# A change to a kernel

A Trainium2 kernel in raw Bass. Each change is traced through the code before it is run; then its result is given, and at the end why.

## The inputs

From the reference program:

~~~python
D_MODEL = 1024
BATCH = 1
SEQ = 256
DEPTH = 2
PLE_DIM = 256
D_MIX = D_MODEL
CONV_WIDTH = D_MIX // 4
CONV_GROUPS = 4
CONV_KERNEL = 31
SSD_WIDTH = D_MIX // 2
SSD_HEADDIM = 64
SSD_HEADS = SSD_WIDTH // SSD_HEADDIM
SSD_NGROUPS = 2
SSD_STATE = 128
SSD_CONV = 4
SSD_CHUNK = 128
MLA_HEADS = 4
MLA_NOPE_DIM = 64
MLA_ROPE_DIM = 32
MLA_V_DIM = D_MIX // 4 // MLA_HEADS
MLA_WIDTH = MLA_HEADS * MLA_V_DIM
MLA_Q_RANK = D_MODEL // 4
MLA_KV_RANK = D_MODEL // 8
ROPE_BASE = 10000.0
Q_BLOCK = 128
D_FF = 7 * D_MODEL // 2
N_EXPERTS = 8
TOP_K = 2
MOE_BLOCK = 128
N_DENSE = (DEPTH + 1) // 2
N_MOE = DEPTH // 2
CONV_IN = 2 * CONV_WIDTH
SSD_XBC = SSD_WIDTH + 2 * SSD_NGROUPS * SSD_STATE
IN_COLS = CONV_IN + SSD_WIDTH + SSD_XBC + SSD_HEADS + MLA_Q_RANK + MLA_KV_RANK + MLA_ROPE_DIM
RMS_EPS = 1e-6
LN_EPS = 1e-5
kernel_name = 'hybrid_conv_ssd_mla_moe_ple_trunk'
~~~

The reference program's inputs, by name, type and shape:

~~~text
x: float32 [1, 256, 1024]
p: float32 [2, 1, 256, 256]
positions: int32 [1, 256]
attn_norm_g: float32 [2, 1024]
w_in: float32 [2, 1024, 2472]
conv_dw_w: float32 [2, 31, 256]
conv_dw_b: float32 [2, 256]
conv_ln_g: float32 [2, 256]
conv_ln_b: float32 [2, 256]
ssd_conv_w: float32 [2, 4, 1024]
ssd_conv_b: float32 [2, 1024]
ssd_dt_bias: float32 [2, 8]
ssd_a_log: float32 [2, 8]
ssd_d: float32 [2, 8]
ssd_norm_g: float32 [2, 512]
mla_q_norm_g: float32 [2, 256]
mla_w_uq: float32 [2, 256, 384]
mla_kv_norm_g: float32 [2, 128]
mla_w_ukv: float32 [2, 128, 512]
w_out: float32 [2, 1024, 1024]
ffn_norm_g: float32 [2, 1024]
dense_w_gate: float32 [1, 1024, 3584]
dense_w_up: float32 [1, 1024, 3584]
dense_w_down: float32 [1, 3584, 1024]
moe_router: float32 [1, 1024, 8]
moe_w_gate: float32 [1, 8, 1024, 3584]
moe_w_up: float32 [1, 8, 1024, 3584]
moe_w_down: float32 [1, 8, 3584, 1024]
ple_norm_g: float32 [2, 1024]
ple_w_gate: float32 [2, 1024, 1024]
ple_w_proj: float32 [2, 256, 1024]
final_norm_g: float32 [1024]
~~~

## The kernel

This version passes the check below. Parts that the changes do not touch are left out, as marked.

~~~python
from contextlib import ExitStack
import numpy as np
import concourse.bass as bass
from concourse import mybir
F32 = mybir.dt.float32
F32R = mybir.dt.float32r
I32 = mybir.dt.int32
U32 = mybir.dt.uint32
ALU = mybir.AluOpType
ACT = mybir.ActivationFunctionType
AX = mybir.AxisListType
P = 128
D = 1024
KT = D // P
SEQ = 256
NT = SEQ // P
# ... lines 17 to 19 left out
CK = 31
# ... lines 21 to 25 left out
SCONV = 4
# ... lines 27 to 33 left out
QD = NOPE + ROPE
# ... lines 35 to 42 left out
LN_EPS = 1e-5
C_CONV, C_Z, C_XBC = 0, 2 * CONVW, 2 * CONVW + SSDW
C_SM = C_XBC + XBC
# ... lines 46 to 52 stand in the diff
HALF_K = KT // 2
OUT_ORDER = (3, 1, 2, 0)
EXPERT_UNITS = 6 * NCB
# ... lines 56 to 65 left out
def layout(parts):
    at, out = 0, {}
    for name, n in parts:
        out[name] = at
        at += n
    return out, at
CONST_PARTS = [("ident", P), ("tri", P), ("ones", P), ("group", P), ("iota", P), ("mask", 2 * P), ("inv", HR)]
LAYER_PARTS = [("g_attn", KT), ("g_ffn", KT), ("g_ple", KT), ("cw", 2 * CK), ("cb", 2), ("lng", 2), ("lnb", 2),
# ... lines 74 to 77 left out
def trunk(nc, params, x, p, positions, w_in, w_uq, w_ukv, w_out, dense_g, dense_u, dense_d, router,
          moe_g, moe_u, moe_d, ple_g, ple_p, final_g, out):
    with ExitStack() as ctx:
        def sb(name, n, dt=F32):
            return ctx.enter_context(nc.sbuf_tensor(name, [P, n], dt))
        def sem(name):
            return ctx.enter_context(nc.semaphore(name))
        def shared(name, n, over, n_over):
            at = -(-nc.sbuf_base // 32) * 32
            buf = sb(name, n)
            return buf, nc.alloc_sbuf_tensor_at(over, [P, n_over], F32R, offset=at)
# ... lines 89 to 91 left out
        h_b = sb("h", NT * D)
        xs_b = sb("xs", NT * D)
        xT_b, xT_r = shared("xT", 2 * NT * D, "xT_parts", 2 * NT * D)
# ... lines 95 to 99 left out
        rt = sb("rt", KT * NE)
        rt_r = sb("rt_parts", 2 * KT * NE, F32R)
# ... lines 102 to 104 left out
        tinyi = sb("tinyi", 2 * 8, U32)
        route = sb("route", 6 * NE)
        order = sb("order", 1 + 4 * PAIRS, I32)
# ... lines 108 to 114 stand in the diff
            return par[:, CONST_AT[name]:CONST_AT[name] + n]
        def lp(L, name, i=0, n=1):
            a = CONST_N + L * LAYER_N + LAYER_AT[name] + i
            return par[:, a:a + n]
        ident, tri, ones, group, iota = (const(n) for n in ("ident", "tri", "ones", "group", "iota"))
        mask = const("mask", 2 * P)
        class View:
            def __init__(self, buf, at, end):
                self.buf, self.at, self.end = buf, at, end
            def __call__(self, n):
                a, self.at = self.at, self.at + n
                assert self.at <= self.end, (self.at, self.end)
                return self.buf[:, a:a + n]
        va = View(arena_a, 0, FKT * SEQ)
        cpad = va(2 * (CK - 1 + SEQ)).rearrange("p (m s) -> p m s", m=2)
# ... lines 130 to 142 left out
        sm_f = vb(NT * SMW)
        sm = sm_f.rearrange("p (t c) -> p t c", t=NT)
# ... lines 145 to 160 left out
        prT = [prT_f[:, 0:MH * P].rearrange("p (h b q) -> p h b q", h=MH, b=1),
               prT_f[:, MH * P:].rearrange("p (h b q) -> p h b q", h=MH, b=2)]
        YW = SSDW + MH * VD
# ... lines 164 to 169 stand in the diff
        dhs = xs_b[:, NT * FB:].rearrange("p (t c) -> p t c", t=NT)
        xg_hi = arena_b_r[:, 0:KT * P].rearrange("p (k s) -> p k s", k=KT)
        xg_lo = arena_b_r[:, KT * P:2 * KT * P].rearrange("p (k s) -> p k s", k=KT)
        vf = View(arena_b, 2 * KT * P, B_SIZE)
# ... lines 174 to 177 left out
        heavy_y = vf(D)
# ... lines 179 to 182 left out
        xl = xT_r[:, 0:KT * 3 * LIGHT].rearrange("p (k r s) -> p k r s", k=KT, r=3)
        xl_hi_lo = [xl[:, kt, 0:2, :].rearrange("p r s -> p (r s)") for kt in range(KT)]
        xl_lo_hi = [xl[:, kt, 1:3, :].rearrange("p r s -> p (r s)") for kt in range(KT)]
        vx = View(xT_b, KT * 3 * LIGHT, 2 * NT * D)
        sgT, hx = vx(8 * LIGHT), vx(8 * LIGHT)
        fold = vx(LIGHT)
        ysb, selgT_f = (heavy_y, vx(D)), (heavy_selgT, vx(NT * P))
# ... lines 190 to 196 left out
        gfin = arena_a[:, 4 * SEQ:4 * SEQ + D]
        wq = wq_b[:, :].rearrange("p (k n) -> p k n", k=2)
        rt_v = rt[:, :].rearrange("p (k n) -> p k n", k=KT)
        rt_hi = rt_r[:, 0:KT * NE].rearrange("p (k n) -> p k n", k=KT)
        rt_lo = rt_r[:, KT * NE:].rearrange("p (k n) -> p k n", k=KT)
# ... lines 202 to 229 left out
        place, key = (hs_f[:, ranked_at + i * NE:ranked_at + i * NE + NE] for i in (6, 7))
# ... lines 231 to 234 left out
        loaded = [sem(f"loaded{s}") for s in range(SLOTS)]
        hi_ready, lo_ready, unit_used = sem("hi_ready"), sem("lo_ready"), sem("unit_used")
        x_hi_ready, y_hi_ready, conv_hi_ready, h_hi_ready, p_hi_ready, rt_ready = (sem(n) for n in (
            "x_hi_ready", "y_hi_ready", "conv_hi_ready", "h_hi_ready", "p_hi_ready", "rt_ready"))
        moe_x_hi, moe_h_hi = sem("moe_x_hi"), sem("moe_h_hi")
        params_in, pos_in, wsmall_in = (sem(n) for n in ("params_in", "pos_in", "wsmall_in"))
        x_in = [sem(f"x_in{t}") for t in range(NT)]
        ptok_in, gfin_in, out_ready, out_done = (sem(n) for n in ("ptok_in", "gfin_in", "out_ready", "out_done"))
        table_in, eps_ready = sem("table_in"), sem("eps_ready")
        h_ready, sumsq, ms_ready, rms_ready, xs_ready = (sem(n) for n in (
            "h_ready", "sumsq", "ms_ready", "rms_ready", "xs_ready"))
        conv_ready, csq_ready, chn_ready = (sem(n) for n in (
            "conv_ready", "csq_ready", "chn_ready"))
        (xtap_ready, xbc_ready, pads_ready) = (sem(n) for n in ("xtap_ready", "xbc_ready", "pads_ready"))
        (dtn_ready, dte_ready, dtu_ready, dtl_ready, nega_ready, adt_ready, acsd_ready, ea_ready,
         dec_ready, mix_ready, xdd_ready, ygz_ready, gss_ready, grm_ready, ytok_ready) = (
             sem(n) for n in ("dtn_ready", "dte_ready", "dtu_ready", "dtl_ready", "nega_ready", "adt_ready",
                              "acsd_ready", "ea_ready", "dec_ready", "mix_ready", "xdd_ready",
                              "ygz_ready", "gss_ready", "grm_ready", "ytok_ready"))
        (lss_ready, lrm_ready, qk_ready, score_ready, prob_ready, yT_ready) = (
            sem(n) for n in ("lss_ready", "lrm_ready", "qk_ready", "score_ready",
                             "prob_ready", "yT_ready"))
        (chosen_ready, dv_ready, ev_ready, flag_ready, sel_ready, selg_ready) = (sem(n) for n in (
# ... lines 258 to 263 stand in the diff
                self.free = [sem(f"free{b}") for b in range(8)]
                self.count = [0] * 8
                self.uses = {}
# ... lines 267 to 274 left out
            def filled(self, eng, name):
                b, n = self.uses[name]
                eng.wait_ge(self.full[b], n)
                return psum[:, b, :]
            def is_free(self, name):
                return self.free[self.uses[name][0]]
# ... lines 281 to 283 left out
        banks = Banks()
        g_full, g_free, u_full, u_free = (sem(n) for n in ("g_full", "g_free", "u_full", "u_free"))
        sgT_ready, uT_full, hx_ready = (sem(n) for n in ("sgT_ready", "uT_full", "hx_ready"))
        selgT_full, selgT_ready, gain_diag = (sem(n) for n in ("selgT_full", "selgT_ready", "gain_diag"))
        hT_full, hT_free, d_full, ysb_ready, sc_full, sc_free, xg_full, xg_free, consts_ready = (sem(n) for n in (
# ... lines 289 to 308 left out
        def by_cols(w, c0, n=SEQ):
            return [(w.rearrange("(k p) n -> p k n", p=P)[:, :, c0:c0 + n], KT, n)]
# ... lines 311 to 313 left out
        def whole_rows(w, i):
            return [(w.rearrange("(k p) n -> p k n", p=P)[:, 2 * i:2 * i + 2, :], 2, D)]
        def layer_front(L):
            wi, wo = w_in[L], w_out[L]
            return (sum((by_cols(wi, C_CONV + SEQ * i) for i in range(2)), []) + by_rows(wi, C_SM, SMW)
# ... lines 319 to 334 left out
        FRONT = layer_front(0)
        NF = len(FRONT)
        before_moe = FRONT + [swiglu_unit(dense_g[0], dense_u[0], dense_d[0], c)
                              for c in range(EXPERT_UNITS)] + layer_ple(0) + layer_front(1)
        after_moe = layer_ple(1)
# ... lines 340 to 346 stand in the diff
        def turn(g):
            return TURN[g] if g < N0 else S0 + g - N0
        def read_out(g):
            return last_reader[g] if EXACT[g] else (lo_ready, turn(g) + 1)
# ... lines 351 to 360 left out
        def _(pe):
            mm, tr = nc.tensor.matmul, nc.tensor.transpose
            used = [0]
            def unit():
                g = len(last_reader)
                k = before_moe[g][1]
                if EXACT[g]:
# ... lines 368 to 371 left out
            def unit_done(last=None, key=None):
                if key is None:
                    used[0] += 1
                    last.then_inc(unit_used, 1)
                    last_reader.append((unit_used, used[0]))
                else:
                    b, n = banks.uses[key]
                    last_reader.append((banks.full[b], n))
            def product(o, a, b, first, final):
                mm(o, a[0], b[0], start=first, stop=False)
                mm(o, a[0], b[1], start=False, stop=False)
                return mm(o, a[1], b[0], start=False, stop=final)
            def at(parts, *index):
                return tuple(x[index] for x in parts)
            ALLP = slice(None)
            xTp, pTp = (xT_hi, xT_lo), (pT_hi, pT_lo)
            def transpose_x(key, added=None, bank0=0):
                for b in range(4):
                    o = banks.fill(pe, (key, b), bank0 + b)
                    for q in range(2):
                        for t in range(NT):
# ... lines 393 to 397 left out
                            last = mm(o[:, c:c + P], h[:, t, kt * P:kt * P + P], by, start=True, stop=True)
                    last.then_inc(banks.is_full((key, b)), 1)
                    xT_banks[b] = banks.taken((key, b))
            xT_banks = {}
# ... lines 402 to 428 stand in the diff
                        last.then_inc(banks.is_full(keys[t]), 1)
                if i:
# ... lines 431 to 443 stand in the diff
                    pe.wait_ge(*banks.taken(("sm", L, t)))
                o = banks.fill(pe, ("cqT", L), 4)
                for k in range(2):
                    for t in range(NT):
                        last = tr(o[:, k * SEQ + t * P:k * SEQ + t * P + P],
                                  sm[:, t, S_CQ + k * P:S_CQ + k * P + P], ident)
                last.then_inc(banks.is_full(("cqT", L)), 1)
                o = banks.fill(pe, ("ckvT", L), 5)
                for t in range(NT):
                    last = tr(o[:, t * P:t * P + P], sm[:, t, S_CKV:S_CKV + KVRANK], ident)
# ... lines 454 to 458 left out
                for t in range(NT):
                    key = ("q", L, t)
                    o = banks.fill(pe, key, 2 + t)
                    for k in range(2):
                        last = mm(o[:, 0:MH * QD], cqT[:, k, t * P:t * P + P], wq[:, k, :], start=k == 0, stop=k == 1)
                    last.then_inc(banks.is_full(key), 1)
                for t in range(NT):
                    o = banks.fill(pe, ("kv", L, t), 4 + t)
                    mm(o, ckvT[:, t * P:t * P + P], wkv_b[:, :], start=True, stop=True).then_inc(
# ... lines 468 to 470 left out
                half_product(zk, (6, 7), 512, 0)
# ... lines 472 to 484 left out
                mm(o[:, 2 * SH:3 * SH], ones, adt[:, 0:SH], start=True, stop=True).then_inc(
# ... lines 486 to 569 left out
                mm(o, group, cacc.rearrange("p m s -> p (m s)"), start=True, stop=True).then_inc(
# ... lines 571 to 592 left out
                mm(o, group, csq.rearrange("p m s -> p (m s)"), start=True, stop=True).then_inc(
# ... lines 594 to 597 left out
                keys = [("o", L, t, half) for t in range(NT) for half in range(2)]
# ... lines 599 to 628 left out
            def dense():
# ... lines 630 to 634 left out
                keys = [(t, half) for t in range(NT) for half in range(2)]
# ... lines 636 to 686 left out
            for L in range(DEPTH):
# ... lines 688 to 690 left out
                if L == DEPTH - 1:
                    pe.wait_ge(gain_diag, KT)
                    for half in range(2):
                        o = banks.fill(pe, ("gain", half), 7 - half)
                        mm(o, ones, heavy_y[:, half * 512:half * 512 + 512], start=True, stop=True).then_inc(
# ... lines 696 to 717 left out
            mm(o[:, 2 * NE:3 * NE], ones, chosen[:, NE:2 * NE], start=False, stop=True).then_inc(
# ... lines 719 to 900 left out
            for half in range(2):
                keys, bs = [("pg", 1, half, t) for t in range(NT)], ((4, 5), (6, 7))[half]
                for i in range(2):
                    w = after_unit(1 + 2 * half + i, HALF_K)
                    for t in range(NT):
# ... lines 906 to 911 left out
                        if i:
                            last.then_inc(banks.is_full(keys[t]), 1)
# ... lines 914 to 931 left out
        def _(sp):
# ... lines 933 to 943 left out
            def experts(i):
                for k in range(2):
                    at = i * 2 + (k + 1)
# ... lines 947 to 951 left out
                    for c in range(EXPERT_UNITS):
                        if isinstance(i, int) and i == k == 0 and c < SLOTS:
                            sp.wait_ge(*read_out(N0 + c - SLOTS))
# ... lines 955 to 971 left out
        def _(pool):
            pool.dma_start(pos_i[:, :], positions).then_inc(pos_in, 16)
            for L in range(DEPTH):
# ... lines 975 to 981 left out
                if L == DEPTH - 1:
                    pool.wait_ge(lo_ready, S0)
                    for kt in range(KT):
                        nc.gpsimd.tensor_tensor(heavy_y[:, kt * P:kt * P + P], ident,
                                                lp(L, "g_ffn", kt).to_broadcast([P, P]), ALU.mult).then_inc(gain_diag, 1)
# ... lines 987 to 989 left out
            pool.dma_start(gfin, final_g.rearrange("(a n) -> a n", a=1).to_broadcast([P, D])).then_inc(gfin_in, 16)
        @block.scalar
        def _(act):
            A = nc.scalar.activation
            def split(g, i=0, k=0, wait=None):
                act.wait_ge(loaded[g % SLOTS], landed(g, i, k))
                if wait is not None:
                    act.wait_ge(*wait)
                elif turn(g) >= SPLITS:
                    act.wait_ge(*last_reader[PARTED[turn(g) - SPLITS]])
                A(part(w_hi, g, sizes[g]), raw(g, sizes[g]), ACT.Copy).then_inc(hi_ready, 1)
# ... lines 1001 to 1019 left out
            def roots(k, quarters):
                act.wait_ge(sumsq, 4 * (k + 1))
                if k:
                    warmed()
                act.wait_ge(ms_ready, 2 * (k + 1))
                for t in range(NT):
# ... lines 1026 to 1041 stand in the diff
                    last.then_inc(x_hi_ready, 1)
            def mixers(L):
# ... lines 1044 to 1049 stand in the diff
                    A(cos_t, tr1, ACT.Sin).then_inc(trig_ready, 1)
                warm_up()
                for t in range(NT):
                    o = banks.filled(act, ("sm", L, t))
                    for i, (c0, n) in enumerate(((S_CQ, QRANK), (S_CKV, KVRANK))):
# ... lines 1055 to 1060 stand in the diff
                def take_xbc(j):
                    o = banks.filled(act, ("xbc", L, j))
                    for q in range(2):
                        m = 2 * j + q
                        A(xbcT[:, m, :], o[:, q * SEQ:q * SEQ + SEQ], ACT.Copy,
                          scale=lp(L, "sw", m * SCONV + SCONV - 1))
                    A(xpad[:, 2 * j:2 * j + 2, SCONV - 1:], o.rearrange("p (m s) -> p m s", m=2), ACT.Copy).then_inc(
# ... lines 1068 to 1070 left out
                A(nega, lp(L, "alog", 0, SH), ACT.Exp).then_inc(nega_ready, 1)
# ... lines 1072 to 1074 left out
                for k in range(2):
                    last = A(cqT[:, k, :], o[:, k * SEQ:k * SEQ + SEQ], ACT.Copy, scale=lp(L, "qg", k))
                last.then_inc(banks.is_free(("cqT", L)), 1)
                o = banks.filled(act, ("ckvT", L))
                A(ckvT, o[:, 0:SEQ], ACT.Copy, scale=lp(L, "kvg")).then_inc(banks.is_free(("ckvT", L)), 1)
# ... lines 1080 to 1083 left out
                def silu_xbc(m0, m1):
                    for m in range(m0, m1):
                        if m % 2 == 0:
                            act.wait_ge(xtap_ready, 4 * L + m // 2 + 1)
                        A(xbcT[:, m, :], xbcT[:, m, :], ACT.Silu, bias=lp(L, "sb", m)).then_inc(xbc_ready, 1)
                for t in range(NT):
                    o = banks.filled(act, ("q", L, t))
                    A(qf[:, t, :, :], o[:, 0:MH * QD].rearrange("p (h d) -> p h d", h=MH), ACT.Copy).then_inc(
                        banks.is_free(("q", L, t)), 1)
                for t in range(NT):
                    o = banks.filled(act, ("kv", L, t)).rearrange("p (h d) -> p h d", h=MH)
                    A(kf[:, t, :, 0:NOPE], o[:, :, 0:NOPE], ACT.Copy)
                    A(vs[:, t, :, :], o[:, :, NOPE:], ACT.Copy).then_inc(banks.is_free(("kv", L, t)), 1)
# ... lines 1097 to 1101 left out
                for name, buf in (("qT", qT), ("kT", kT)):
                    for t in range(NT):
                        o = banks.filled(act, (name, L, t))
                        A(buf[0:QD, :, t * P:t * P + P], o[0:QD, :].rearrange("p (h s) -> p h s", h=MH),
                          ACT.Copy).then_inc(banks.is_free((name, L, t)), 1)
                o = banks.filled(act, ("btok", L))
                A(btok.rearrange("p g n -> p (g n)"), o[:, 0:SG * SN], ACT.Copy).then_inc(
# ... lines 1109 to 1127 left out
                for j in range(3):
                    o = banks.filled(act, ("prT", L, j))
                    A(prT_f[:, j * 512:(j + 1) * 512], o, ACT.Copy).then_inc(banks.is_free(("prT", L, j)), 1)
                o = banks.filled(act, ("st", L))
                A(st, o, ACT.Copy).then_inc(banks.is_free(("st", L)), 1)
# ... lines 1133 to 1140 left out
                A(grm, gss, ACT.Sqrt, scale=SG / SSDW, bias=eps_rms).then_inc(grm_ready, 1)
# ... lines 1142 to 1144 left out
                def take_yT(j):
                    o = banks.filled(act, ("yT", L, j))
                    for q in range(2):
                        m = 2 * j + q
                        last = A(yT_hi[:, 2 + m, :], o[:, q * SEQ:q * SEQ + SEQ], ACT.Copy,
                                 scale=lp(L, "sng", m) if j < 2 else 1.0)
# ... lines 1151 to 1157 left out
                split(f + 12)
                act.wait_ge(chn_ready, L + 1)
                for m in range(2):
                    last = A(csq[:, m, :], cacc[:, m, :], ACT.Silu, scale=lp(L, "lng", m), bias=lp(L, "lnb", m))
                last.then_inc(conv_hi_ready, 1)
                act.wait_ge(conv_hi_ready, 2 * L + 1)
                A(yT_hi[:, 0:2, :], csq, ACT.Copy).then_inc(conv_hi_ready, 1)
                for i in range(13, 16 if L == 0 else 14):
                    split(f + i)
# ... lines 1167 to 1169 left out
            for L in range(DEPTH):
                f = NF + L * (N0 - NF)
                if L == 0:
# ... lines 1173 to 1179 stand in the diff
                for i in range(4):
                    square(3 * L + 1, i, o_added)
                if L == 0:
                    split(f + 2)
                take_xT(3 * L + 1, L, "g_ffn")
                roots(3 * L + 1, o_added)
                if L == 0:
                    act.wait_ge(rstd_ready, 1)
                    h_done = [(t, half, banks.taken(("d", t, half))) for t, half in quarters]
                    for c in range(EXPERT_UNITS):
                        cb = c // 4
                        if c < 4 * NCB and c % 4 == 1:
                            for t in range(NT):
# ... lines 1193 to 1195 left out
                                A(dsg[:, t, :], o, ACT.Silu, scale=rstd[:, t:t + 1]).then_inc(banks.is_free(("g", cb, t)), 1)
                        if c < EXPERT_UNITS - 1:
                            split(f + c + SPLITS)
                        if (4 < c < 4 * NCB and c % 4 == 1) or c == 4 * NCB:
                            for t in range(NT):
                                o = banks.filled(act, ("hT", cb - 1, t))
                                A(hT_hi[:, 4 * cb - 4:4 * cb, t * P:t * P + P],
                                  o.rearrange("p (k s) -> p k s", k=4), ACT.Copy).then_inc(h_hi_ready, 1)
                else:
# ... lines 1205 to 1208 left out
                    def take_heavy(i, half):
                        act.wait_ge(xg_full, xg_done(i, 0, half))
                        A(xg_hi[:, 4 * half:4 * half + 4, :],
                          psum[:, (0, 7)[half], :].rearrange("p (k s) -> p k s", k=4), ACT.Copy).then_inc(moe_x_hi, 1)
# ... lines 1213 to 1224 left out
                    def light_take(i, ch, u):
# ... lines 1226 to 1229 left out
                        A((sg_f, hs_f)[u][:, 0:n],
                          psum[:, 2 * u:2 * u + n // 512, :].rearrange("p b c -> p (b c)"), ACT.Copy).then_inc(
# ... lines 1232 to 1236 left out
                    def take_gates(i, k):
                        act.wait_ge(selgT_full, step_done(i, k))
                        A(selgT_f[k], psum[:, 7, 0:NT * P], ACT.Copy).then_inc(selgT_ready, 1)
                    def heavy_hi(i, r):
                        act.wait_ge(hT_full, hT_done(i, 0, r))
                        A(ehT_hi[:, 4 * r:4 * r + 4, :], psum[:, (4, 7)[r % 2], :].rearrange("p (k s) -> p k s", k=4),
                          ACT.Copy).then_inc(moe_h_hi, 1)
# ... lines 1244 to 1250 left out
                    def take_y(i, k):
                        for half in range(2):
                            act.wait_ge(d_full, d_done(i, k, half))
                            A(ysb[k][:, half * 512:half * 512 + 512], psum[:, 5 + half, :], ACT.Copy).then_inc(
# ... lines 1255 to 1276 left out
                    def light_step(i):
                        for c in range(EXPERT_UNITS):
# ... lines 1279 to 1294 left out
                            elif c == 38:
# ... lines 1296 to 1298 left out
                            split(N0 + c + SPLITS, i, 1, moe_reader(i, 1, c))
# ... lines 1300 to 1308 left out
                A(pT_hi, o.rearrange("p (k s) -> p k s", k=2), ACT.Copy).then_inc(p_hi_ready, 1)
                for i in range(4):
                    square(3 * L + 2, i, h_done)
                if L == 0:
                    split(f + EXPERT_UNITS + 2)
                take_xT(3 * L + 2, L, "g_ple")
# ... lines 1315 to 1320 left out
                def gates(half):
                    for t in range(NT):
                        o = banks.filled(act, ("pg", L, half, t))
                        buf = sg if half == 0 else hs
                        A(buf[:, t, :], o, ACT.Sigmoid, scale=rstd[:, t:t + 1]).then_inc(banks.is_free(("pg", L, half, t)), 1)
                f = NF + EXPERT_UNITS
                if L == 0:
                    split(f + 3)
# ... lines 1329 to 1334 stand in the diff
                    split(N0 + 4, n_iter, 0, after_reader(1, n_iter))
                    gates(0)
                    first_half_squares()
# ... lines 1338 to 1340 left out
        def _(dve):
# ... lines 1342 to 1347 left out
            def means_of(k, by_half=False):
                for t in range(NT):
                    i = t if by_half else 2 * t
                    dve.wait_ge(sumsq, 4 * k + i + 1)
                    V.tensor_scalar(ms[:, t:t + 1], ss[:, 2 * t:2 * t + 1], 1.0 / D, RMS_EPS, ALU.mult,
# ... lines 1353 to 1367 left out
            def split(g, i=0, k=0):
                dve.wait_ge(hi_ready, i * PAIR_UNITS + k * EXPERT_UNITS + turn(g) + 1)
                V.tensor_tensor(part(w_lo, g, sizes[g]), raw(g, sizes[g]), f32(part(w_hi, g, sizes[g])),
                                ALU.subtract).then_inc(lo_ready, 1)
            def rest(lo, exact, hi, gain=None):
                if gain is None:
# ... lines 1374 to 1390 stand in the diff
                        last = rest(xT_lo[:, kt, :], o[:, q * SEQ:q * SEQ + SEQ], xT_hi[:, kt, :], lp(L, gain, kt))
                    last.then_inc(banks.is_free((("n", k), b)), 1)
# ... lines 1393 to 1424 left out
            def mixers(L):
                V.memset(cpad[:, :, 0:CK - 1], 0.0)
                V.memset(xpad[:, :, 0:SCONV - 1], 0.0).then_inc(pads_ready, 1)
                dve.wait_ge(pads_ready, L + 1)
                f = L * (N0 - NF)
                def conv_taps(j0, j1):
                    for j in range(j0, j1):
                        for m in range(2):
                            src, w, o = cpad[:, m, j:j + SEQ], lp(L, "cw", m * CK + j), cacc[:, m, :]
                            if j == 0:
                                ins = V.tensor_scalar(o, src, w, lp(L, "cb", m), ALU.mult, ALU.add)
                            else:
                                ins = V.scalar_tensor_tensor(out=o, in0=src, scalar=w, in1=o, op0=ALU.mult,
                                                             op1=ALU.add)
                        if j == CK - 1:
                            ins.then_inc(conv_ready, 1)
                        else:
                            step(ins)
                def xbc_taps(j):
                    dve.wait_ge(*banks.taken(("xbc", L, j)))
                    for i in range(SCONV - 1):
                        for m in (2 * j, 2 * j + 1):
                            o = xbcT[:, m, :]
                            ins = V.scalar_tensor_tensor(out=o, in0=xpad[:, m, i:i + SEQ],
                                                         scalar=lp(L, "sw", m * SCONV + i), in1=o,
# ... lines 1450 to 1454 left out
                    angles()
                dve.wait_ge(*banks.taken(("conv", L, 1)))
                o = banks.filled(dve, ("conv", L, 0))
# ... lines 1458 to 1464 stand in the diff
                    ins = V.tensor_tensor(dtx[:, t * SH:t * SH + SH], so[t][:, 0:SH], lp(L, "dtb", 0, SH), ALU.add)
                step(ins)
                V.scalar_tensor_tensor(out=dtn, in0=dtx, scalar=-1.0, in1=dtx, op0=ALU.mult, op1=ALU.min).then_inc(
                    dtn_ready, 1)
                for t in range(NT):
                    V.tensor_copy(sm[:, t, S_KR:S_KR + ROPE], so[t][:, S_KR:S_KR + ROPE])
                dve.wait_ge(lrm_ready, L + 1)
                step(V.reciprocal(lrs, lrm))
                for t in range(NT):
                    V.tensor_scalar(sm[:, t, S_CQ:S_CQ + QRANK], so[t][:, S_CQ:S_CQ + QRANK], lrs[:, t:t + 1],
                                    None, ALU.mult)
                    V.tensor_scalar(sm[:, t, S_CKV:S_CKV + KVRANK], so[t][:, S_CKV:S_CKV + KVRANK],
                                    lrs[:, 2 + t:3 + t], None, ALU.mult).then_inc(banks.is_free(("sm", L, t)), 1)
# ... lines 1478 to 1486 stand in the diff
                dve.wait_ge(dtl_ready, L + 1)
                step(V.tensor_tensor(dtc, dtl, dtc, ALU.subtract))
# ... lines 1489 to 1500 left out
                step(rotate(sm[:, :, S_KR:S_KR + HR], sm[:, :, S_KR + HR:S_KR + ROPE], c3, s3, *tmp))
                for t in range(NT):
# ... lines 1503 to 1508 stand in the diff
                    s_ = s3[:, t:t + 1, :].to_broadcast([P, MH, HR])
                    tmp = [xdd[:, i * MH * HR:(i + 1) * MH * HR].rearrange("p (h r) -> p h r", h=MH)
                           for i in range(4)]
                    last = rotate(qf[:, t, :, NOPE:NOPE + HR], qf[:, t, :, NOPE + HR:], ct, s_, *tmp)
# ... lines 1513 to 1522 stand in the diff
                V.tensor_tensor(dst, acs[:, 2 * SH:], acs[:, 0:SH], ALU.subtract).then_inc(acsd_ready, 1)
                for t in range(NT):
                    o = banks.filled(dve, ("xtok", L, t))
                    V.tensor_tensor(heads(xd[:, t, :]), heads(o), bc(dt[:, t * SH:t * SH + SH], SHD), ALU.mult)
                    V.tensor_tensor(heads(dx[:, t, :]), heads(o), bc(lp(L, "dskip", 0, SH), SHD),
# ... lines 1528 to 1533 left out
                scale = float(QD) ** -0.5
                o = banks.filled(dve, ("sc", L, 0))
                step(V.scalar_tensor_tensor(out=sc[0], in0=heads(o, MH), scalar=scale,
# ... lines 1537 to 1541 left out
                for j in range(2):
                    o = banks.filled(dve, ("sc", L, 1 + j))
                    v = sc[1][:, 2 * j:2 * j + 2, :]
                    step(V.scalar_tensor_tensor(out=v, in0=heads(o, 2), scalar=scale,
# ... lines 1546 to 1562 left out
                for t in range(NT):
                    for g in range(SG):
                        dve.wait_ge(dec_ready, 4 * L + 2 * t + g + 1)
# ... lines 1566 to 1572 stand in the diff
                        banks.is_free(("yd", L, t)), 1)
                o = banks.filled(dve, ("yo", L))
                V.tensor_tensor(heads(xdd), heads(o), bc(ea, SHD), ALU.mult).then_inc(banks.is_free(("yo", L)), 1)
# ... lines 1576 to 1598 left out
                split(f + 11)
                def take_yT(j, n):
                    dve.wait_ge(y_hi_ready, 3 * L + n)
                    o = banks.filled(dve, ("yT", L, j))
                    for q in range(2):
                        m = 2 * j + q
                        last = rest(yT_lo[:, 2 + m, :], o[:, q * SEQ:q * SEQ + SEQ], yT_hi[:, 2 + m, :],
                                    lp(L, "sng", m) if j < 2 else None)
# ... lines 1607 to 1642 left out
            def experts():
# ... lines 1644 to 1703 left out
                for half in range(2):
# ... lines 1705 to 1709 left out
                    last.then_inc(banks.is_free(("gain", half)), 1)
# ... lines 1711 to 1729 left out
                def build_selg(i, k):
                    for t in range(NT):
                        at, gate = column(slot_of, t, i, k), column(gate_of, t, i, k)
# ... lines 1733 to 1808 left out
                def light_step(i):
                    for c in range(EXPERT_UNITS):
                        ch = c // 8
                        split(N0 + c + SPLITS, i, 1)
                        if c == 0:
                            build_selg(i, 1)
                        elif c in (3, 5, 7, 14):
                            add_back(i, (3, 5, 7, 14).index(c))
                        elif c == 9:
                            build_sel(i + 1, 0)
                        elif c in (11, 19):
                            light_gated(i, ch - 1)
                        elif c in (13, 21):
                            light_rest(i, ch - 1)
                        elif c == 27:
                            light_gated(i, NCH - 2)
                        elif c == 29:
                            light_rest(i, NCH - 2)
                        elif c == 32:
                            light_gated(i, NCH - 1)
                        elif c == 34:
                            light_rest(i, NCH - 1)
                            take_heavy(i + 1, 0)
                        elif c == 38:
# ... lines 1833 to 1843 left out
            V.memset(eps_ln, LN_EPS).then_inc(eps_ready, 1)
            dve.wait_ge(params_in, 16)
            n_iter = None
# ... lines 1847 to 1853 stand in the diff
                    split(f + 2)
                take_xT(3 * L + 1, L, "g_ffn")
                rstd_of(3 * L + 1)
                if L == 0:
# ... lines 1858 to 1860 left out
                    for c in range(EXPERT_UNITS):
                        cb = c // 4
                        if c < EXPERT_UNITS - 1:
                            split(f + c + SPLITS)
# ... lines 1865 to 1871 left out
                        if (4 < c < 4 * NCB and c % 4 == 1) or c == 4 * NCB:
                            for t in range(NT):
                                dve.wait_ge(h_hi_ready, NT * (cb - 1) + t + 1)
                                o = banks.filled(dve, ("hT", cb - 1, t))
                                w = (slice(None), slice(4 * cb - 4, 4 * cb), slice(t * P, t * P + P))
# ... lines 1877 to 1921 left out
    for L in range(DEPTH):
# ... lines 1923 to 1944 left out
~~~

## The check

Each version is built for the chip and then run in the instruction-level simulator with its race detector on. The run must end, and the outputs must be finite and agree with the reference within bounds. A version can fail by a data race, a semaphore race, a deadlock, NaN or inf, wrong values, a read of memory that it has not written, or a refusal by the build. The simulator fills memory that was never written with NaN and refuses most reads of bytes that still belong to an earlier tile.

## Change 1, to the kernel above

~~~diff
--- before.py
+++ after.py
@@ -46,7 +46,7 @@
 SMW = SH + QRANK + KVRANK + ROPE
 S_CQ, S_CKV, S_KR = SH, SH + QRANK, SH + QRANK + KVRANK
 B_SIZE = NT * SMW + 2 * NT * SSDW + 2 * NT * MH * QD + NT * MH * VD + 2 * MH * SEQ + 3 * SEQ
-IN_UNITS = 10
+RAW_IN = (0, 6, 7, 8, 9)
 SLOTS = 7
 UNIT = 2048
 SPLITS = 3
@@ -108,7 +108,6 @@
         psum = ctx.enter_context(nc.psum_tensor("psum", [P, 8, 512], F32))
         h = h_b[:, :].rearrange("p (t d) -> p t d", t=NT)
         xs = xs_b[:, :].rearrange("p (t d) -> p t d", t=NT)
-        xT = xT_b[:, 0:NT * D].rearrange("p (k s) -> p k s", k=KT)
         xT_hi = xT_r[:, 0:NT * D].rearrange("p (k s) -> p k s", k=KT)
         xT_lo = xT_r[:, NT * D:].rearrange("p (k s) -> p k s", k=KT)
         def const(name, n=P):
@@ -164,6 +163,9 @@
         ytok = xs_b[:, 0:NT * YW].rearrange("p (t c) -> p t c", t=NT)
         xdd = xs_b[:, NT * YW:NT * YW + SSDW]
         yT_hi, yT_lo = xT_hi, xT_lo
+        z_f = z.rearrange("p t c -> p (t c)")
+        xT = [z_f[:, kt * SEQ:kt * SEQ + SEQ] for kt in range(KT // 2)] + [
+            xs_b[:, kt * SEQ:kt * SEQ + SEQ] for kt in range(KT // 2)]
         squares = [xs_b[:, i * 512:i * 512 + 512] for i in range(3)]
         diag = xs_b[:, 3 * 512:3 * 512 + NT * P].rearrange("p (t s) -> p t s", t=NT)
         dsg = xs_b[:, 0:NT * FB].rearrange("p (t c) -> p t c", t=NT)
@@ -258,6 +260,7 @@
             "chosen_ready", "dv_ready", "ev_ready", "flag_ready", "sel_ready", "selg_ready"))
         trig_arg, trig_ready = sem("trig_arg"), sem("trig_ready")
         dve_step, rstd_ready = sem("dve_step"), sem("rstd_ready")
+        exact_by_act, exact_by_dve = sem("exact_by_act"), sem("exact_by_dve")
         class Banks:
             def __init__(self):
                 self.full = [sem(f"full{b}") for b in range(8)]
@@ -340,7 +343,7 @@
         N0 = len(before_moe)
         sizes = [k * n for _, k, n in before_moe] + [UNIT] * (EXPERT_UNITS + len(after_moe))
         last_reader = []
-        EXACT = [g < IN_UNITS or N0 - NF <= g < N0 - NF + IN_UNITS for g in range(N0)]
+        EXACT = [g in RAW_IN or g - (N0 - NF) in RAW_IN for g in range(N0)]
         TURN = [g - sum(EXACT[:g]) for g in range(N0)]
         PARTED = [g for g in range(N0) if not EXACT[g]]
         S0 = len(PARTED)
@@ -402,27 +405,39 @@
             def wait_xT(kt):
                 if kt // 2 in xT_banks:
                     pe.wait_ge(*xT_banks.pop(kt // 2))
+            def wait_exact(L, kt):
+                if kt % 2 == 0:
+                    b = kt // 2
+                    pe.wait_ge((exact_by_act, exact_by_dve)[b % 2], 2 * L + b // 2 + 1)
             def channels_by_tokens(key, b):
+                exact = EXACT[len(last_reader)]
                 w = unit()
                 o = banks.fill(pe, key, b)
                 for m in range(2):
                     for kt in range(KT):
-                        wait_xT(kt)
-                        last = mm(o[:, m * SEQ:m * SEQ + SEQ], w[:, kt, m * P:m * P + P], xT[:, kt, :],
-                                  start=kt == 0, stop=kt == KT - 1)
+                        if exact:
+                            if m == 0:
+                                wait_exact(key[1], kt)
+                            last = mm(o[:, m * SEQ:m * SEQ + SEQ], w[:, kt, m * P:m * P + P], xT[kt],
+                                      start=kt == 0, stop=kt == KT - 1)
+                        else:
+                            wait_xT(kt)
+                            last = product(o[:, m * SEQ:m * SEQ + SEQ], at(w, ALLP, kt, slice(m * P, m * P + P)),
+                                           at(xTp, ALLP, kt), kt == 0, kt == KT - 1)
                 last.then_inc(banks.is_full(key), 1)
                 unit_done(key=key)
-            def half_product(keys, bs, n, i, exact=True):
+            def half_product(keys, bs, n, i):
+                exact = EXACT[len(last_reader)]
                 w = unit()
                 for t in range(NT):
                     o = banks.fill(pe, keys[t], bs[t]) if i == 0 else psum[:, bs[t], :]
                     for q in range(HALF_K):
                         kt = HALF_K * i + q
-                        wait_xT(kt)
                         if exact:
-                            last = mm(o[:, 0:n], xT[:, kt, t * P:t * P + P], w[:, q, :],
+                            last = mm(o[:, 0:n], xT[kt][:, t * P:t * P + P], w[:, q, :],
                                       start=kt == 0, stop=kt == KT - 1)
                         else:
+                            wait_xT(kt)
                             last = product(o[:, 0:n], at(xTp, ALLP, kt, slice(t * P, t * P + P)), at(w, ALLP, q),
                                            kt == 0, kt == KT - 1)
                     if i:
@@ -431,13 +446,13 @@
                     unit_done(key=keys[1])
                 else:
                     unit_done(last)
-            def tokens_by_channels(keys, bs, n, exact=False):
+            def tokens_by_channels(keys, bs, n):
                 for i in range(2):
-                    half_product(keys, bs, n, i, exact)
+                    half_product(keys, bs, n, i)
             def mixers(L):
                 for j in range(2):
                     channels_by_tokens(("conv", L, j), 4 + j)
-                tokens_by_channels([("sm", L, t) for t in range(NT)], (2, 3), SMW, True)
+                tokens_by_channels([("sm", L, t) for t in range(NT)], (2, 3), SMW)
                 for j in range(2):
                     channels_by_tokens(("xbc", L, j), 6 + j)
                 for t in range(NT):
@@ -1026,16 +1041,16 @@
                     half = [b for a, b, _ in quarters if a == t][1]
                     A(rms[:, t:t + 1], ss[:, 2 * t + half:2 * t + half + 1], ACT.Sqrt, scale=1.0 / D,
                       bias=ms[:, t:t + 1]).then_inc(rms_ready, 1)
-            def take_exact_xT(k, L):
-                for b in (0, 2):
-                    o = banks.filled(act, (("n", k), b))
-                    for q in range(2):
-                        kt = 2 * b + q
-                        last = A(xT[:, kt, :], o[:, q * SEQ:q * SEQ + SEQ], ACT.Copy, scale=lp(L, "g_attn", kt))
-                    last.then_inc(banks.is_free((("n", k), b)), 1)
             def take_xT(k, L, gain):
                 for b in range(4):
                     o = banks.filled(act, (("n", k), b))
+                    if k % 3 == 0 and b % 2 == 0:
+                        for q in range(2):
+                            last = A(xT[2 * b + q], o[:, q * SEQ:q * SEQ + SEQ], ACT.Copy,
+                                     scale=lp(L, gain, 2 * b + q))
+                        last.then_inc(exact_by_act, 1)
+                    elif k % 3 == 0:
+                        act.wait_ge(exact_by_dve, 2 * L + b // 2 + 1)
                     for q in range(2):
                         kt = 2 * b + q
                         last = A(xT_hi[:, kt, :], o[:, q * SEQ:q * SEQ + SEQ], ACT.Copy, scale=lp(L, gain, kt))
@@ -1044,6 +1059,7 @@
                 f = L * (N0 - NF)
                 o = banks.filled(act, ("conv", L, 1))
                 A(csq.rearrange("p m s -> p (m s)"), o, ACT.Sigmoid).then_inc(banks.is_free(("conv", L, 1)), 1)
+                split(f + 4)
                 if L == 0:
                     act.wait_ge(trig_arg, 1)
                     A(sin_t, tr0, ACT.Sin)
@@ -1055,6 +1071,7 @@
                         A(xd[:, t, i * QRANK:i * QRANK + n], o[:, c0:c0 + n], ACT.Square,
                           accum_out=lss[:, 2 * i + t:2 * i + t + 1]).then_inc(lss_ready, 1)
                 warmed()
+                split(f + 5)
                 act.wait_ge(lss_ready, 4 * (L + 1))
                 A(lrm[:, 0:2], lss[:, 0:2], ACT.Sqrt, scale=1.0 / QRANK, bias=eps_rms)
                 A(lrm[:, 2:4], lss[:, 2:4], ACT.Sqrt, scale=1.0 / KVRANK, bias=eps_rms).then_inc(lrm_ready, 1)
@@ -1173,7 +1190,9 @@
                     norm(0, [(t, half, (x_in[t], 16)) for t, half in quarters])
                 else:
                     norm(3 * L, h_added, squared=2)
-                take_exact_xT(3 * L, L)
+                take_xT(3 * L, L, "g_attn")
+                for g in range(1 + L, 4):
+                    split(L * (N0 - NF) + g)
                 mixers(L)
                 warm_up()
                 o_added = [(t, half, banks.taken(("o", L, t, half))) for t, half in quarters]
@@ -1329,6 +1348,7 @@
                     gates(0)
                     split(f + 4)
                     first_half_squares()
+                    split(N0 - NF + 1)
                     gates(1)
                 else:
                     split(N0 + 3, n_iter, 0, after_reader(0, n_iter))
@@ -1374,17 +1394,17 @@
                     return V.tensor_tensor(lo, exact, f32(hi), ALU.subtract)
                 return V.scalar_tensor_tensor(out=lo, in0=exact, scalar=gain, in1=f32(hi), op0=ALU.mult,
                                               op1=ALU.subtract)
-            def take_exact_xT(k, L):
-                for b in (1, 3):
+            def take_xT(k, L, gain):
+                def exact(b):
                     o = banks.filled(dve, (("n", k), b))
                     for q in range(2):
-                        kt = 2 * b + q
-                        last = V.tensor_scalar(xT[:, kt, :], o[:, q * SEQ:q * SEQ + SEQ], lp(L, "g_attn", kt), None,
+                        last = V.tensor_scalar(xT[2 * b + q], o[:, q * SEQ:q * SEQ + SEQ], lp(L, gain, 2 * b + q), None,
                                                ALU.mult)
-                    last.then_inc(banks.is_free((("n", k), b)), 1)
-            def take_xT(k, L, gain):
+                    last.then_inc(exact_by_dve, 1)
                 for b in range(4):
-                    dve.wait_ge(x_hi_ready, 4 * (k - k // 3 - 1) + b + 1)
+                    if k % 3 == 0 and b in (0, 2):
+                        exact(b + 1)
+                    dve.wait_ge(x_hi_ready, 4 * k + b + 1)
                     o = banks.filled(dve, (("n", k), b))
                     for q in range(2):
                         kt = 2 * b + q
@@ -1458,7 +1478,9 @@
                 V.tensor_tensor(cpad[:, :, CK - 1:], o.rearrange("p (m s) -> p m s", m=2),
                                 csq, ALU.mult).then_inc(banks.is_free(("conv", L, 0)), 1)
                 dve.wait_ge(*banks.taken(("conv", L, 0)))
-                conv_taps(0, 10)
+                split(f + 4)
+                conv_taps(0, 3)
+                split(f + 5)
                 dve.wait_ge(lss_ready, 4 * (L + 1))
                 so = [banks.filled(dve, ("sm", L, t)) for t in range(NT)]
                 for t in range(NT):
@@ -1478,9 +1500,9 @@
                 dve.wait_ge(dte_ready, L + 1)
                 V.tensor_scalar(dtu, dte, 1.0, None, ALU.add).then_inc(dtu_ready, 1)
                 dve.wait_ge(dtu_ready, L + 1)
-                conv_taps(10, 17)
+                conv_taps(3, 8)
                 xbc_taps(0)
-                conv_taps(17, 20)
+                conv_taps(8, 12)
                 step(V.scalar_tensor_tensor(out=dtc, in0=dtu, scalar=-1.0, in1=dte, op0=ALU.add, op1=ALU.subtract))
                 step(V.reciprocal(dtn, dtu))
                 step(V.tensor_tensor(dtc, dtc, dtn, ALU.mult))
@@ -1503,6 +1525,7 @@
                     V.tensor_copy(kf[:, t, :, NOPE:],
                                   sm[:, t, S_KR:S_KR + ROPE].unsqueeze(1).to_broadcast([P, MH, ROPE]))
                 xbc_taps(2)
+                conv_taps(12, 14)
                 for t in range(NT):
                     dve.wait_ge(*banks.taken(("q", L, t)))
                     ct = c3[:, t:t + 1, :].to_broadcast([P, MH, HR])
@@ -1513,10 +1536,10 @@
                     if t < NT - 1:
                         step(last)
                 last.then_inc(qk_ready, 1)
-                conv_taps(20, 23)
+                conv_taps(14, 19)
                 xbc_taps(3)
                 split(f + 10)
-                conv_taps(23, 26)
+                conv_taps(19, 24)
                 o = banks.filled(dve, ("acs", L))
                 V.tensor_copy(acs, o[:, 0:3 * SH]).then_inc(banks.is_free(("acs", L)), 1)
                 dve.wait_ge(*banks.taken(("acs", L)))
@@ -1566,7 +1589,7 @@
                         v = dec[:, t, 4 * g:4 * g + 4, :]
                         V.tensor_tensor(v, v, cbm[:, t, g:g + 1, :].to_broadcast([P, 4, P]), ALU.mult).then_inc(
                             mix_ready, 1)
-                conv_taps(26, CK)
+                conv_taps(24, CK)
                 for t in range(NT):
                     o = banks.filled(dve, ("yd", L, t))
                     V.tensor_tensor(ytok[:, t, 0:SSDW], o, dx[:, t, :], ALU.add).then_inc(
@@ -1847,7 +1870,11 @@
             for L in range(DEPTH):
                 f = NF + L * (N0 - NF)
                 norm(3 * L, by_half=L > 0)
-                take_exact_xT(3 * L, L)
+                if L:
+                    split(f - NF + 1)
+                take_xT(3 * L, L, "g_attn")
+                for g in range(1 + L, 4):
+                    split(f - NF + g)
                 mixers(L)
                 means_of(3 * L + 1)
                 if L == 0:
~~~

### Trace

1. Hunks, in order.
   - `IN_UNITS = 10` becomes `RAW_IN = (0, 6, 7, 8, 9)`.
   - The exact `xT` view leaves `xT_b`. It becomes a list: kt 0..3 in `z_f`, kt 4..7 in `xs_b[:, 0:1024]`.
   - New semaphores `exact_by_act` and `exact_by_dve`.
   - `EXACT` marks units 0, 6..9 of each front, so units 1..5 become hi/lo.
   - PE: `wait_exact`, and both product helpers choose their path by `EXACT[len(last_reader)]`.
   - ACT and DVE: `take_exact_xT` is folded into `take_xT`; `x_hi_ready` is recounted.
   - ACT and DVE gain splits of units 1..5 per layer; the `conv_taps` ranges move.

2. Bank sharing in `take_xT`. Can ACT and DVE read one PSUM bank together, which the Trainium skill's PSUM page calls a collision even for two reads?
   - Even b, k=0: ACT does exact, then hi, then `x_hi_ready`. DVE reads that bank only after `dve.wait_ge(x_hi_ready, 4 * k + b + 1)`.
   - Odd b: DVE runs `exact(b)` first and increments `exact_by_dve`. ACT waits `2 * L + b // 2 + 1` (b=1 gives 1, b=3 gives 2; at L=1, 3 and 4), then reads hi. DVE reads again after `x_hi_ready`.
   - Each bank is handed over in turn, and `is_free` comes from the last DVE read. For k=1, 2, 4, 5 only hi then lo run.

3. Does this handover form a cycle?
   - DVE: exact(1), wait hi 1, lo 0, wait hi 2, lo 1, exact(3), wait hi 3.
   - ACT: b=0 with no DVE wait, hi 1; b=1 waits exact(1), hi 2; b=2 free, hi 3; b=3 waits exact(3). DVE runs exact(3) after hi 2 only. No cycle.

4. `x_hi_ready` counts. ACT now increments four times for every k, so k=1 waits from 5 and k=5 ends at 24. The old `k - k // 3 - 1` skipped k=0 and 3. The new form is right. Each of `x_hi_ready`, `exact_by_act` and `exact_by_dve` has one incrementing engine, so no wait on them can be met by a foreign increment.

5. PE waits.
   - Unit 0 is exact in both fronts: `g - (N0 - NF)` is 0 at layer 1. With m=0 it waits kt 0 act 2L+1, kt 2 dve 2L+1, kt 4 act 2L+2, kt 6 dve 2L+2, which match the increments. Units 6..9 follow on the same queue.
   - Unit 1 is the first product; `wait_xT` pops `xT_banks` 0..3, whose count is the DVE free after lo, itself after hi. Both halves are covered.

6. Operand shapes. `xT[kt]` is [P, 256] fp32 in SBUF, with raw weights. The product path takes `at(w, ALLP, kt, slice(...))` and `at(xTp, ALLP, kt)`, both float32r and K=128. For `half_product` the operands are as in the earlier product path. The start flags of the m=1 group fall after the m=0 group is complete, so clearing the bank's bits is harmless.

7. Split order. hi and lo counts rest on `turn`, so both engines must split in turn order.
   - Layer 0 ACT: 1, 2, 3 after `take_xT`, then 4 and 5 in `mixers`, then from 10 on. DVE: 1, 2, 3, then 4 before `conv_taps(0, 3)`, 5 after it, then 10 and 11.
   - Layer 1 ACT: N0-NF+1 in the PLE block right after `split(f + 4)`, then +2, +3, +4, +5. DVE: +1 after `norm`, +2 and +3 after `take_xT`, +4, +5. They agree; +0 is exact and takes no turn, if `f + 4` is the last PLE unit, as the previous chain implies.

8. Can a split wait for a reader that itself needs it?
   - Turns 0..2 (units 1, 2, 3) have no reader wait.
   - Unit 4 waits unit 1's reader, ("conv",0,1) full; ACT has already taken that bank. Unit 5 waits unit 2's reader, in the first half of sm; ACT has already squared from the full sm banks.
   - Unit 10 waits for 3, 11 for 4, 12 for 5, all early PE work.
   - Layer 1: +1 waits the third PLE unit back, which `gates(0)` has waited on; +2 and +3 wait for the last pg units, before the norm transposes on PE; +4 and +5 as in layer 0.

9. PE against DVE in `mixers`. PE needs lo of 4 and 5 before xbc 0 and 1. DVE does 4 after conv 0 and hi 4; ACT's hi 4 needs conv 1 only. DVE's 5 needs ACT's hi 5, which comes after sm full, and sm needs only units 2 and 3. DVE's sm work follows, and ACT's `lrm` does not precede its split. No cycle.

10. Loads. Unit 7 waits for unit 0's full; unit 8 waits `lo_ready` of turn 0 + 1; 9..12 wait lo of 2..5; 13 waits unit 6's reader. All are produced without the load being waited for. The ACT wait `loaded` is on units already streamed within 7 slots.

11. `S0` grows by 10. `pool.wait_ge(lo_ready, S0)` and the MoE turns use `S0`, so they move together. The residue of S0 modulo `SPLITS` changes; EXPERT_UNITS is 6*NCB, a multiple of 3, so buffers still rotate steadily from pass to pass. The helper `part` is left out.

12. The `xs_b` home. `squares[0]` and `squares[1]` cover columns 0..1023. ACT's square writes come before `roots`, which waits `sumsq` 4(k+1); `rms_ready`, DVE, `diag` and PE follow before the n banks fill. So DVE's write of `xT[6]` is ordered after them. `diag` is at 1536..1791 and `xdd` at 1536..2047: no overlap with 0..1023.

13. `ytok` covers 0..1535 and overlaps kt 4..7. Is it written while PE still needs exact units? DVE writes `ytok` after `banks.filled(dve, ("yd", L, t))`. PE matmuls complete in program order, so this closes if units 6..9 precede yd on PE. The first z unit is issued at `half_product(zk, (6, 7), 512, 0)`, before the acs matmuls; xbc 2 and 3 must be done before DVE's `xbc_taps(3)`, ahead of acs. The second zk half lies in left-out lines.

14. The `z_f` home. `z` is written by ACT from the zk banks; those fill only after both zk units. If xbc 2 and 3 come before zk, all exact reads end with zk's full. The order and the ACT line are left out. Nothing printed contradicts it. At layer 1, earlier arena users finish before the h sums that feed the norm, hence before the new writes. Other scratch views over z in left-out lines cannot be checked.

15. `xT_hi` and `yT_hi` share bytes as before. `yT` writes follow PE banks filled after the products. The `conv_taps` ranges 0,3,8,12,14,19,24,CK are contiguous, so every tap runs once and `conv_ready` fires at the last. Three-term float32r products are already used in other units, so precision should hold.

16. Weighing: no printed fault. The riskiest new access is PE reading `xT[kt]` in `z_f` and `xs_b`. Its start is closed by `wait_exact`; its end rests on PE order and `banks.filled(dve, ("yd", L, t))`, with a residual doubt over the unseen z lines. The forecast is a pass; were it to fail, a race on `z_f` or `xs_b` would be the likeliest way.

Verdict before the run: it passes the check (chance of passing: 77 in 100).

### Result

The version passed the check. It also gave the right result on a Trainium2 chip.

## Why change 1 passed

A near version failed with a data race:

~~~text
PsumBankConflict: PSUM bank conflict (core 0): Activation READ(psum) and the earlier DVE READ(psum) both use PSUM bank 1, partitions 0-31, and nothing orders them: the earlier instruction is DVE instruction #9 and engine Activation is only synchronized with DVE instructions through #7.
[cut]
~~~

From that version to this one:

~~~diff
--- before.py
+++ after.py
@@ -1050,4 +1050,6 @@
                                      scale=lp(L, gain, 2 * b + q))
                         last.then_inc(exact_by_act, 1)
+                    elif k % 3 == 0:
+                        act.wait_ge(exact_by_dve, 2 * L + b // 2 + 1)
                     for q in range(2):
                         kt = 2 * b + q
~~~

The easiest break was a PSUM bank read by two engines. For k = 0 and 3 each norm bank is read three times, exact, hi and lo, by ACT and DVE together. For odd b the exact read is DVE's: `exact`, called one turn earlier, at even b, as `exact(b + 1)`, ends in `last.then_inc(exact_by_dve, 1)`, and `act.wait_ge(exact_by_dve, 2 * L + b // 2 + 1)` holds ACT's hi read until then. The values are 1 and 2 at L = 0, 3 and 4 at L = 1. For even b, ACT does both its reads before `last.then_inc(x_hi_ready, 1)`, and DVE's lo read waits `4 * k + b + 1`.

The near version differs by that `elif` and its wait alone. Its message names ACT reading PSUM bank 1, which DVE #9 also reads, while ACT is synchronized with DVE only through #7. With the default `bank0=0` (the call is left out), bank 1 is b = 1, so #9 is likely one of the two `V.tensor_scalar` of `exact(1)`; the message does not print the instruction.

The deciding rule comes from the message and the Trainium skill's PSUM page alike: two engines must not read one bank and quadrant together, reads against reads included. No chip run of the near version is shown.

The trace in hindsight. The forecast was right, and step 2 decided it: it found the shared bank and the wait that closes it, with the right counts.

One detail is false. Step 7 puts the split of `N0 - NF + 1` "right after `split(f + 4)`"; `first_half_squares()` stands between them. Turn order is unaffected.

Steps 7, 8, 10 and 14 rest partly on left-out lines: the PLE unit count, the loader, and who writes `z`. Step 11 leaves `part` unseen. The pass on simulator and chip settles the doubt of steps 13 and 14 for this version, that `z_f` or `xs_b` might be overwritten too early. It does not show which line orders that.

To carry over. When a PSUM bank gains a second reader on another engine, check for a semaphore between each pair of reads on different engines, even though neither writes.
